# A change to a kernel

A Trainium2 kernel in Tile. Each change is traced through the code before it is run; then its result is given, and at the end why.

## The reference

~~~python
import jax, jax.numpy as jnp
from jax import lax
import numpy as np
D_MODEL = 1024
BATCH = 1
SEQ = 512
DEPTH = 1
CHUNK = 64
D_CONV = 512
CONV_WIDTH = 31
N_HEADS = 8
HEAD_DIM = 64
D_ATTN = N_HEADS * HEAD_DIM
D_MIX = D_CONV + D_ATTN
Q_BLOCK = 128
D_FF = 2816
EPS = 1e-6
N_IN = 2 * D_CONV + 3 * D_ATTN + N_HEADS
kernel_name = "hybrid_conv_fox_macaron_block"
def rms_norm(x, g):
    xf = x.astype(jnp.float32)
    y = xf * lax.rsqrt(jnp.mean(xf * xf, axis=-1, keepdims=True) + EPS)
    return (y * g.astype(jnp.float32)).astype(x.dtype)
def layer_norm(x, g, b):
    xf = x.astype(jnp.float32)
    mu = jnp.mean(xf, axis=-1, keepdims=True)
    xc = xf - mu
    y = xc * lax.rsqrt(jnp.mean(xc * xc, axis=-1, keepdims=True) + EPS)
    return (y * g.astype(jnp.float32) + b.astype(jnp.float32)).astype(x.dtype)
def swiglu_ffn(h, w13, w2):
    gate, up = jnp.split(h @ w13, 2, axis=-1)
    return (jax.nn.silu(gate) * up) @ w2
def conv_module(a, g, conv_w, conv_b, ln_g, ln_b):
    u = a * jax.nn.sigmoid(g)
    u_pad = jnp.pad(u, ((0, 0), (CONV_WIDTH - 1, 0), (0, 0)))
    y = lax.conv_general_dilated(
        u_pad, conv_w[:, None, :].astype(u.dtype), window_strides=(1,), padding="VALID",
        dimension_numbers=("NWC", "WIO", "NWC"), feature_group_count=D_CONV)
    y = y + conv_b.astype(y.dtype)
    y = layer_norm(y, ln_g, ln_b)
    return jax.nn.silu(y)
def forgetting_attention(q, k, v, f_logit):
    seq = q.shape[1]
    log_f = jax.nn.log_sigmoid(f_logit.astype(jnp.float32))
    cum = jnp.cumsum(log_f, axis=1).transpose(0, 2, 1)
    scale = HEAD_DIM ** -0.5
    outs = []
    for i in range(seq // Q_BLOCK):
        q0, q1 = i * Q_BLOCK, (i + 1) * Q_BLOCK
        qb, kb, vb = q[:, q0:q1], k[:, :q1], v[:, :q1]
        s = jnp.einsum("bqhd,bkhd->bhqk", qb, kb, preferred_element_type=jnp.float32) * scale
        s = s + cum[:, :, q0:q1, None] - cum[:, :, None, :q1]
        qpos = jnp.arange(q0, q1)
        kpos = jnp.arange(q1)
        s = jnp.where(kpos[None, :] <= qpos[:, None], s, -jnp.inf)
        p = jax.nn.softmax(s, axis=-1)
        outs.append(jnp.einsum("bhqk,bkhd->bqhd", p.astype(vb.dtype), vb))
    return jnp.concatenate(outs, axis=1)
def setup_inputs(seed: int = 0) -> dict:
    key = jax.random.key(seed)
    ks = jax.random.split(key, 24)
    f32 = jnp.float32
    def nrm(k, shape, scale):
        return jax.random.normal(k, shape, f32) * scale
    def gain(k, shape):
        return 1.0 + 0.05 * jax.random.normal(k, shape, f32)
    L = DEPTH
    return {
        "x": jax.random.normal(ks[0], (BATCH, SEQ, D_MODEL), f32),
        "ffn1_norm": gain(ks[1], (L, D_MODEL)),
        "ffn1_w13": nrm(ks[2], (L, D_MODEL, 2 * D_FF), D_MODEL ** -0.5),
        "ffn1_w2": nrm(ks[3], (L, D_FF, D_MODEL), D_FF ** -0.5),
        "mix_norm": gain(ks[4], (L, D_MODEL)),
        "w_in": nrm(ks[5], (L, D_MODEL, N_IN), D_MODEL ** -0.5),
        "conv_w": nrm(ks[6], (L, CONV_WIDTH, D_CONV), CONV_WIDTH ** -0.5),
        "conv_b": nrm(ks[7], (L, D_CONV), 0.02),
        "conv_ln_g": gain(ks[8], (L, D_CONV)),
        "conv_ln_b": nrm(ks[9], (L, D_CONV), 0.02),
        "forget_b": jax.random.uniform(ks[10], (L, N_HEADS), f32, minval=1.0, maxval=4.0),
        "out_norm_conv": gain(ks[11], (L, D_CONV)),
        "out_norm_attn": gain(ks[12], (L, D_ATTN)),
        "w_out": nrm(ks[13], (L, D_MIX, D_MODEL), D_MIX ** -0.5),
        "ffn2_norm": gain(ks[14], (L, D_MODEL)),
        "ffn2_w13": nrm(ks[15], (L, D_MODEL, 2 * D_FF), D_MODEL ** -0.5),
        "ffn2_w2": nrm(ks[16], (L, D_FF, D_MODEL), D_FF ** -0.5),
        "final_norm": gain(ks[17], (D_MODEL,)),
    }
def reference(x, ffn1_norm, ffn1_w13, ffn1_w2, mix_norm, w_in, conv_w, conv_b, conv_ln_g,
              conv_ln_b, forget_b, out_norm_conv, out_norm_attn, w_out, ffn2_norm, ffn2_w13,
              ffn2_w2, final_norm):
    bsz, seq, _ = x.shape
    splits = [D_CONV, 2 * D_CONV, 2 * D_CONV + D_ATTN, 2 * D_CONV + 2 * D_ATTN,
              2 * D_CONV + 3 * D_ATTN]
    for l in range(DEPTH):
        x = x + 0.5 * swiglu_ffn(rms_norm(x, ffn1_norm[l]), ffn1_w13[l], ffn1_w2[l])
        h = rms_norm(x, mix_norm[l])
        proj = h @ w_in[l]
        a, g, q, k, v, fl = jnp.split(proj, splits, axis=-1)
        y_conv = conv_module(a, g, conv_w[l], conv_b[l], conv_ln_g[l], conv_ln_b[l])
        heads = (bsz, seq, N_HEADS, HEAD_DIM)
        y_attn = forgetting_attention(q.reshape(heads), k.reshape(heads), v.reshape(heads),
                                      fl + forget_b[l].astype(fl.dtype))
        y_attn = y_attn.reshape(bsz, seq, D_ATTN)
        y = jnp.concatenate([rms_norm(y_conv, out_norm_conv[l]),
                             rms_norm(y_attn, out_norm_attn[l])], axis=-1)
        x = x + y @ w_out[l]
        x = x + 0.5 * swiglu_ffn(rms_norm(x, ffn2_norm[l]), ffn2_w13[l], ffn2_w2[l])
    return rms_norm(x, final_norm)
_drawn_inputs = setup_inputs
def setup_inputs(seed=0):
    import zlib
    import numpy as np
    out = dict(_drawn_inputs(seed))
    spreads = {}
    factors = {'conv_b': 2.867, 'conv_ln_b': 5.665, 'ffn2_norm': 3.948}
    for name, (base, spread) in spreads.items():
        noise = np.random.default_rng([zlib.crc32(name.encode()), seed]).standard_normal(out[name].shape)
        drawn = base * np.exp(spread * noise) if base else spread * noise
        out[name] = __import__('jax').numpy.asarray(drawn.astype(out[name].dtype))
    for name, factor in factors.items():
        out[name] = (out[name] * factor).astype(out[name].dtype)
    return out
~~~

## The kernel

This version passes the check below. Parts that the changes do not touch are left out, as marked.

~~~python
from contextlib import ExitStack, contextmanager
import numpy as np
import concourse.bass as bass
import concourse.tile as tile
from concourse import mybir
from concourse._compat import with_exitstack
F32 = mybir.dt.float32
F32R = mybir.dt.float32r
BF16 = mybir.dt.bfloat16
AF = mybir.ActivationFunctionType
ALU = mybir.AluOpType
AX = mybir.AxisListType
P = 128
T = 512
D = 1024
KD = D // P
FF = 2816
NJ = FF // P
HALF = NJ // 2
DC = 512
NC = DC // P
TAPS = 31
H = 8
HD = 64
NT = T // P
VC = 260
EPS = 1e-6
BIG = 1e30
ORDER = "c0 c1 c2 c3 v a0 a1 n a2 a3 w0 w1 w2 w3"
EARLY = 2
PIECE = 2
WARM = 10
DVE_CONV = (1, 3)
STACK = (2, 3)
STORES = {1: 0, 4: 2, 7: 5}
LOADS, SPLITS, MISC, PT = 3, 2, 1, 1
BUFS = {"ew": 3, "sm": 4, "sq": 2, "pT": 4}
SEM = 0.15
COPY, ACT = 0.05, 0.07
PENALTY = 40.0
URGENT_IN, URGENT_STATS, URGENT_V, URGENT_LF, URGENT_LN, URGENT_END = 20.0, 200.0, 200.0, 200.0, 200.0, 200.0
URGENT_Q, URGENT_OUT, URGENT = 3.0, 3.0, 50.0
G_FFN1, G_MIX, G_FFN2, G_FINAL, G_OC, G_OA, G_LNG, G_LNB, G_CB = 0, 8, 16, 24, 32, 36, 40, 44, 48
G_CW = 52
G_FB = G_CW + NC * TAPS
N_G = G_FB + H
def f32(ap):
    return ap.bitcast(F32)
class View:
    _bytes = np.empty(0, np.uint8)
    def __init__(self, buf, steps, at):
        self.buf, self.steps, self.at = buf, steps, at
    def __getitem__(self, key):
        return View(self.buf, self.steps + [lambda ap: ap[key]], self.at[key])
    def bitcast(self, dt):
        return View(self.buf, self.steps + [lambda ap: ap.bitcast(dt)], self.at)
    def spread(self, n):
        return View(self.buf, self.steps + [lambda ap: ap.to_broadcast([n, T])], self.at)
    def ap(self):
        if self.buf.tile is None:
            self.buf.tile = self.buf.make()
        ap = self.buf.tile[:]
        for step in self.steps:
            ap = step(ap)
        return ap
    def region(self):
        row = self.buf.row
        p0, f0 = divmod(self.at.__array_interface__["data"][0] - self.buf.base, row)
        p1, f1 = p0 + self.at.shape[0], f0 + 1
        for n, st in zip(self.at.shape[1:], self.at.strides[1:]):
            f1 += (n - 1) * st
        return p0, p1, f0, f1
    @property
    def n(self):
        return self.at[0].size
class Buf:
    def __init__(self, make, dt, slots):
        self.make, self.dt, self.slots, self.tile = make, dt, slots, None
        self.uses, self.left = [], 0
class Slots:
    def __init__(self, n):
        self.free, self.queue = [0.0] * n, []
class Op:
    def __init__(self, engine):
        self.engine, self.emits, self.cost, self.table = engine, [], 0.0, None
        self.before, self.after, self.bufs = {}, [], []
        self.rank, self.waits, self.start, self.end, self.follows = 0.0, 0, 0.0, None, None
class Plan:
    SEM, SAME = SEM, {"V": 0.13, "S": 0.1, "G": 0.13, "PE": 0.0, "Q": 0.0}
    SWITCH = 1.3
    def __init__(self, tc):
        self.tc, self.ops, self.tags, self.joined, self.urgency = tc, [], {}, None, 0.0
    def tile(self, pool, shape, dt, tag, name, bufs=1):
        slots = self.tags.setdefault((id(pool), tag), Slots(bufs))
        buf = Buf(lambda: pool.tile(shape, dt, tag=tag, name=name, bufs=bufs), dt, slots)
        slots.queue.append(buf)
        size = int(np.prod(shape))
        if View._bytes.size < size:
            View._bytes = np.empty(size, np.uint8)
        at = View._bytes[:size].reshape(shape)
        buf.base, buf.row = at.__array_interface__["data"][0], size // shape[0]
        buf.keep = at
        return View(buf, [], at)
    def engine(self, name, target):
        return Engine(self, name, target)
    @contextmanager
    def urgent(self, by):
        before, self.urgency = self.urgency, by if self.urgency == 0.0 else self.urgency
        yield
        self.urgency = before
    def join(self, engine, follows=None):
        self.joined = None
        if engine is not None:
            self.joined = Op(engine)
            self.joined.follows = follows
        return self.joined
    def record(self, engine, target, method, args, kwargs):
        op = self.joined
        if op is None:
            op = Op(engine)
        if not op.emits:
            self.ops.append(op)
            op.rank = op.urgent = self.urgency
        out = kwargs.get("out", args[0] if args else None)
        writes = [out, kwargs.get("accum_out")]
        if method == "tensor_tensor_reduce":
            writes.append(args[-1])
        writes = [w for w in writes if isinstance(w, View)]
        reads = [v for v in list(args) + list(kwargs.values())
                 if isinstance(v, View) and not any(v is w for w in writes)]
        for views, is_write in ((reads, False), (writes, True)):
            for v in views:
                p0, p1, f0, f1 = v.region()
                kept = []
                for use in v.buf.uses:
                    o, w, a0, a1, b0, b1 = use
                    if (is_write or w) and a0 < p1 and p0 < a1 and b0 < f1 and f0 < b1:
                        if o is not op:
                            op.before[id(o)] = o
                        if is_write and p0 <= a0 and a1 <= p1 and f0 <= b0 and b1 <= f1:
                            continue
                    kept.append(use)
                kept.append((op, is_write, p0, p1, f0, f1))
                v.buf.uses = kept
                if v.buf not in op.bufs:
                    op.bufs.append(v.buf)
        cost, table = self.price(engine, method, args, kwargs, out)
        op.cost += cost
        op.table = table or op.table
        def emit():
            real = [a.ap() if isinstance(a, View) else a for a in args]
            kw = {k: a.ap() if isinstance(a, View) else a for k, a in kwargs.items()}
            ins = getattr(target, method)(*real, **kw)
            self.tc.stamp_issue_order_token(ins.ins, engine)
        op.emits.append(emit)
    def price(self, engine, method, args, kwargs, out):
        n = out.n if isinstance(out, View) else 512
        if engine == "PE":
            dt = args[1].buf.dt
            passes = 4 if dt == F32 and method == "matmul" else 2 if dt == F32 else 1
            part = args[1].at[0].size / P if method == "matmul" else 1
            return 0.003 + n * passes / 2400.0 * max(part, 0.25), None
# ... lines 163 to 177 left out
    def schedule(self):
        ops = self.ops
        for i, op in enumerate(ops):
            op.index = i
            for o in op.before.values():
                o.after.append(op)
            op.waits = len(op.before)
            for b in op.bufs:
                b.left += 1
# ... lines 187 to 194 left out
        ready = {e: [] for e in engines}
        table = None
        held = set()
        for op in ops:
            if not op.waits:
                ready[op.engine].append(op)
        order = []
        def earliest(op):
# ... lines 203 to 208 left out
            for b in op.bufs:
                if id(b) not in held:
                    if b.slots.queue[0] is not b or not b.slots.free:
                        return None
                    t = max(t, min(b.slots.free))
            return t
        while len(order) < len(ops):
            best = None
            for e in engines:
                pick = None
                for op in ready[e]:
                    t = earliest(op)
                    if t is None:
                        continue
                    t = max(t, clock[e])
                    rank = op.rank
                    if op.table is not None and op.table != table:
                        rank -= PENALTY
                    key = (t, -rank, op.index)
                    if pick is None or key < pick[0]:
                        pick = (key, t, op)
                if pick and (best is None or pick[1] < best[1]):
                    best = pick
            _, t, op = best
            e = op.engine
            ready[e].remove(op)
            cost = op.cost
            if op.table is not None and op.table != table:
                table = op.table
                cost += self.SWITCH
            op.start, op.end = t, t + cost
            clock[e] = op.end
            order.append(op)
            for b in op.bufs:
                if id(b) not in held:
                    held.add(id(b))
                    b.slots.queue.pop(0)
                    b.slots.free.remove(min(b.slots.free))
                b.left -= 1
                if b.left == 0:
                    b.slots.free.append(max(u[0].end for u in b.uses if u[0].end is not None) + self.SEM)
            for o in op.after:
                o.waits -= 1
                if o.waits == 0:
                    ready[o.engine].append(o)
        return order
    def run(self):
        order = self.schedule()
        for op in order:
            for emit in op.emits:
                emit()
class Engine:
    def __init__(self, plan, name, target):
        self.plan, self.name, self.target = plan, name, target
    def __getattr__(self, method):
        return lambda *args, **kwargs: self.plan.record(self.name, self.target, method, args, kwargs)
@with_exitstack
def block_kernel(ctx: ExitStack, tc, x_d, w13a, w2a, wag, wvf, wqk, wo, w13b, w2b, par_d, out_d):
    nc = tc.nc
    plan = Plan(tc)
    V, S, PE = plan.engine("V", nc.vector), plan.engine("S", nc.scalar), plan.engine("PE", nc.tensor)
    G, Q = plan.engine("G", nc.gpsimd), plan.engine("Q", nc.sync)
    sb = ctx.enter_context(tc.tile_pool(name="sb", bufs=1))
    pp = ctx.enter_context(tc.tile_pool(name="pp", bufs=1, space=bass.MemoryType.PSUM))
    dr = ctx.enter_context(tc.tile_pool(name="dr", bufs=1, space=bass.MemoryType.DRAM))
    def tile_(shape, tag, name, bufs=1, dt=F32):
        return plan.tile(sb, shape, dt, tag, name, bufs)
    def bank(tag, name, bufs=1):
        return plan.tile(pp, [P, T], F32, tag, name, bufs)
    def product_bank(name):
        return bank("mm", name, 3)
    def slot(n, name, dt=F32):
        return tile_([P, T], f"r{n}", name, 1, dt)
    par = tile_([P, N_G], "par", "par")
    with plan.urgent(6000.0):
        Q.dma_start(out=par, in_=par_d)
    x_all = tile_([P, KD, T], "x", "x")
    xs = [x_all[:, k] for k in range(KD)]
    ones = tile_([P, P], "ones", "ones")
    G.memset(ones, 1.0)
    warm = bank("cv", "warm")
    for i in range(WARM):
        PE.matmul(warm[:, :P], ones, ones, start=True, stop=True)
    mean = tile_([P, 32], "mean", "mean")
    G.memset(mean, 1.0 / DC)
    eps = tile_([P, 1], "eps", "eps")
    G.memset(eps, EPS)
    scrap = tile_([P, 1], "scrap", "scrap")
    with plan.urgent(6000.0):
        S.activation(scrap, eps, AF.Sqrt)
    ident = tile_([P, P], "ident", "ident")
    G.affine_select(out=ident, in_=ones, pattern=[[-1, P]], compare_op=ALU.is_equal, fill=0.0,
                    base=0, channel_multiplier=1)
    ident16 = tile_([P, P], "ident16", "ident16", 1, BF16)
    G.affine_select(out=ident16, in_=ones, pattern=[[-1, P]], compare_op=ALU.is_equal, fill=0.0,
                    base=0, channel_multiplier=1)
    sel = tile_([P, NT, P], "sel", "sel")
    G.memset(sel, 0.0)
    mask16 = tile_([P, P], "mask16", "mask16", 1, BF16)
    G.affine_select(out=mask16, in_=sel[:, 0], pattern=[[-1, P]], compare_op=ALU.is_ge, fill=BIG,
                    base=0, channel_multiplier=1)
    for g in range(NT):
        G.memset(sel[32 * g:32 * g + 1, g], 1.0)
    units = []
    for w13, w2 in ((w13a, w2a), (w13b, w2b)):
        for half in range(2):
            units += [(w13, NJ * half + i, KD, P) for i in range(NJ)]
            units += [(w2, KD * half + i, HALF, P) for i in range(KD)]
        if w13 is w13a:
            for piece in ORDER.split():
                n = int(piece[1:] or 0)
                units += {"c": [(wag, 2 * n, KD, P), (wag, 2 * n + 1, KD, P)],
                          "v": [(wvf, i, KD // 2, VC) for i in range(4)],
                          "a": [(wqk, 2 * n, KD, P), (wqk, 2 * n + 1, KD, P)],
                          "n": [], "w": [(wo, 2 * n, KD, P), (wo, 2 * n + 1, KD, P)]}[piece[0]]
    taken = [0]
    def unit():
        i = taken[0]
        taken[0] += 1
        src, idx, k, c = units[i]
        raw = tile_([P, k, c], "raw", f"raw{i}", LOADS)
        hi = tile_([P, k, c], "whi", f"whi{i}", SPLITS, F32R)
        lo = tile_([P, k, c], "wlo", f"wlo{i}", SPLITS, F32R)
        load_and_split(i, raw, hi, lo, 0, k)
        return hi, lo
    def load_and_split(i, raw, hi, lo, a, b):
        src, _, k, _ = units[i]
        Q.dma_start(out=raw[:, a:b], in_=src[units[i][1]].rearrange("p (k c) -> p k c", k=k)[:, a:b])
        S.copy(hi[:, a:b], raw[:, a:b])
        V.tensor_sub(lo[:, a:b], raw[:, a:b], f32(hi[:, a:b]))
    xh = [tile_([P, T], f"xh{k}", f"xh{k}", 1, F32R) for k in range(KD)]
    xl = [tile_([P, T], f"xl{k}", f"xl{k}", 1, F32R) for k in range(KD)]
    def split(hi, lo, src, gain):
        S.activation(hi, src, AF.Copy, scale=gain)
        V.scalar_tensor_tensor(lo, src, gain, f32(hi), ALU.mult, ALU.subtract)
    def split_x(k, g):
        split(xh[k], xl[k], xs[k], par[:, g + k:g + k + 1])
    class Stats:
        def __init__(self, name, n, tag="sq", tokens=T, place=("misc", MISC)):
            self.name, self.n, self.i, self.tag = name, n, 0, tag
            self.acc, self.parts = None, []
            self.w, self.place = tokens // NT, place
        def square(self, src, engine=S):
            sq = tile_([P, T], self.tag, f"sq_{self.name}{self.i}", BUFS[self.tag])[:, :NT * self.w]
            with plan.urgent(URGENT_STATS):
                if engine is S:
                    S.activation(sq, src, AF.Square)
                else:
                    engine.tensor_tensor(sq, src, src, ALU.mult)
            self.i += 1
            return sq
        def add(self, src, engine=V):
            if self.acc is None:
                self.acc = tile_([P, T], "ssq", f"ssq_{self.name}", 2)
                S.activation(self.acc, src, AF.Square)
            else:
                sq = self.square(src)
                with plan.urgent(URGENT_STATS):
                    engine.tensor_add(self.acc, self.acc, sq)
        def sum(self, piece, last, weight=None):
            w = self.w
            if not self.parts:
                self.ps = bank(self.place[0], f"ssq_{self.name}", self.place[1])
            self.parts.append(piece)
            with plan.urgent(URGENT_STATS):
                plan.join("PE")
                for g in range(NT):
                    PE.matmul(self.ps[32 * g:32 * (g + 1), :w], (ones if weight is None else weight)[:, :32],
                              piece[:, g * w:(g + 1) * w], start=len(self.parts) == 1, stop=last)
                plan.join(None)
        def spread(self, c):
            w = self.w
            pb = bank(self.place[0], f"rb_{self.name}", self.place[1])[:, :NT * w]
            plan.join("PE")
            for g in range(NT):
                PE.matmul(pb[:, g * w:(g + 1) * w], sel[:, g], c, start=True, stop=True)
            plan.join(None)
            return pb
        def rstd(self, keep=True):
            if self.acc is not None:
                self.sum(self.acc, True)
            w = self.w
            with plan.urgent(URGENT_STATS):
                c = self.compact = tile_([P, P], "rc", f"rc_{self.name}", 2)[:, :w]
                S.activation(c, self.ps[:, :w], AF.Sqrt, bias=eps, scale=1.0 / self.n)
                V.reciprocal(c, c)
                pb = self.spread(c)
                if not keep:
                    return pb
                r = tile_([P, T], "rstd", f"rstd_{self.name}", 2)
                S.copy(r, pb)
            return r
    stream = []
    def in_turn(step):
        for o in stream:
            step.before[id(o)] = o
    def product(ps, w, ah, al):
        hi, lo = w
        n = len(ah)
        first = None
        for k in range(n):
            step = plan.join("PE", first)
            if first is None:
                first = step
                if taken[0] > 3 or ready == []:
                    in_turn(step)
            PE.matmul(ps, hi[:, k], ah[k], start=k == 0, stop=False)
            PE.matmul(ps, hi[:, k], al[k], start=False, stop=False)
            PE.matmul(ps, lo[:, k], ah[k], start=False, stop=k == n - 1)
            plan.join(None)
        stream[:] = [step]
    def ffn(name, stats, g_next):
        rstd = None
        nstats = None
        for half in range(2):
            ah, al = [], []
            for j in range(HALF):
                pg, pu = (bank("s", f"{name}{n}{half}_{j}", 2) if name == "f1" and half == 0 and j == 1
                          else product_bank(f"{name}{n}{half}_{j}") for n in "gu")
                product(pg, unit(), xh, xl)
                if rstd is None:
                    rstd = stats.rstd()
                gn, un = (tile_([P, T], "ew", f"{name}{n}{half}_{j}", BUFS["ew"]) for n in ("gn", "un"))
                V.tensor_mul(gn, pg, rstd)
                S.activation(gn, gn, AF.Silu)
                product(pu, unit(), xh, xl)
                V.tensor_mul(un, pu, rstd)
                V.tensor_mul(un, un, gn)
                h = slot(2 * j, f"{name}ah{half}_{j}", F32R)
                l = slot(2 * j + 1, f"{name}al{half}_{j}", F32R)
                S.copy(h, un)
                V.tensor_sub(l, un, f32(h))
                ah.append(h)
                al.append(l)
            if half == 1:
                nstats = Stats(f"{name}n", D)
            for d in range(KD if half == 0 or g_next is not None else KD - 2):
                po = product_bank(f"{name}o{half}_{d}")
                product(po, unit(), ah, al)
                V.scalar_tensor_tensor(xs[d], po, 0.5, xs[d], ALU.mult, ALU.add)
                if half == 1:
                    if g_next is not None:
                        split_x(d, g_next)
                    if d < KD - 1:
                        nstats.add(xs[d])
                    else:
                        nstats.sum(nstats.square(xs[d]), False)
        if g_next is not None:
            return nstats
        acc = nstats.acc
        S.activation(scrap, acc[:, 0:1], AF.Sqrt)
        ws = [unit(), unit()]
        for part in range(2):
            ts = slice(part * (T // 2), (part + 1) * (T // 2))
            st = Stats(f"out{part}", D, tokens=T // 2, place=(("misc", MISC), ("s", 2))[part])
            st.sum(acc[:, ts], False)
            for d, w in ((KD - 2, ws[0]), (KD - 1, ws[1])):
                po = product_bank(f"{name}o{d}_{part}")[:, :T // 2]
                product(po, w, [a[:, ts] for a in ah], [a[:, ts] for a in al])
                with plan.urgent(URGENT_END):
                    V.scalar_tensor_tensor(xs[d][:, ts], po, 0.5, xs[d][:, ts], ALU.mult, ALU.add)
                    st.sum(st.square(xs[d][:, ts]), d == KD - 1)
            with plan.urgent(URGENT_END):
                r = st.rstd(False)
                for k in range(KD):
                    V.scalar_tensor_tensor(xs[k][:, ts], xs[k][:, ts], par[:, G_FINAL + k:G_FINAL + k + 1],
                                           r, ALU.mult, ALU.mult)
                    if k in STORES:
                        a = STORES[k]
                        Q.dma_start(out=out_d[:, a:k + 1, ts], in_=x_all[:, a:k + 1, ts])
    st = Stats("in", D)
    early = []
    for i in range(EARLY):
        early.append([tile_([P, KD, P], "raw", f"raw{i}", LOADS)]
                     + [tile_([P, KD, P], f"w{n}", f"w{n}{i}", SPLITS, F32R) for n in ("hi", "lo")])
    for k in range(KD):
        if k % PIECE == 0:
            for i in range(EARLY):
                with plan.urgent(5000.0 - 100 * k - 10 * i):
                    load_and_split(i, *early[i], k, k + PIECE)
        with plan.urgent(4950.0 - 100 * k):
            Q.dma_start(out=xs[k], in_=x_d[:, k, :])
            at_split = len(plan.ops)
            split_x(k, G_FFN1)
    ready = [e[1:] for e in early]
    raw = tile_([P, KD, P], "raw", f"raw{EARLY}", LOADS)
    w = tile_([P, 2, KD, P], "vt", f"w{EARLY}", 1, F32R)
    load_and_split(EARLY, raw, w[:, 0], w[:, 1], 0, KD)
    ready.append([w[:, 0], w[:, 1]])
    taken[0] = EARLY + 1
    last_split = plan.ops[at_split]
    for k in range(KD):
        first = len(plan.ops)
        with plan.urgent(URGENT_IN):
            st.add(xs[k])
        plan.ops[first].before[id(last_split)] = last_split
    later_unit = unit
    def unit():
        return ready.pop(0) if ready else later_unit()
    st = ffn("f1", st, G_MIX)
    one = slot(20, "one")
    G.memset(one, 1.0)
    conv = {}
    mix = {}
    def conv_tile(i):
        pg, pa = product_bank(f"pg{i}"), product_bank(f"pa{i}")
        product(pg, unit(), xh, xl)
        if not mix:
            mix["rstd"] = st.rstd()
        rstd = mix["rstd"]
        gn, an = tile_([P, T], "ew", f"gn{i}", BUFS["ew"]), tile_([P, T], "ew", f"an{i}", BUFS["ew"])
        V.tensor_mul(gn, pg, rstd)
        S.activation(gn, gn, AF.Sigmoid)
        product(pa, unit(), xh, xl)
        V.tensor_mul(an, pa, rstd)
        u = tile_([P, TAPS - 1 + T], f"u{i}", f"u{i}")
        G.memset(u[:, :TAPS - 1], 0.0)
        V.tensor_mul(u[:, TAPS - 1:], an, gn)
        acc = slot(16 + i, f"acc{i}")
        a = bank("cv", f"conv{i}") if i in DVE_CONV else acc
        for j in range(TAPS):
            w = par[:, G_CW + i * TAPS + j:G_CW + i * TAPS + j + 1]
            bias = par[:, G_CB + i:G_CB + i + 1]
            if i in DVE_CONV and j == 0:
                V.tensor_scalar(a, u[:, 0:T], w, bias, ALU.mult, ALU.add)
            elif i in DVE_CONV:
                V.scalar_tensor_tensor(a, u[:, j:j + T], w, a, ALU.mult, ALU.add)
            elif j == 0:
                S.activation(a, u[:, 0:T], AF.Identity, scale=w, bias=bias)
            else:
                t = tile_([P, T], "tap", f"tap{i}_{j}", 2)
                S.activation(t, u[:, j:j + T], AF.Copy, scale=w)
                G.tensor_add(a, a, t)
        if a is not acc:
            S.copy(acc, a)
        plan.urgency = 0.0
        conv[i] = acc
    vt = tile_([P, NT, H * HD], "vt", "vt")
    zf = tile_([P, NT, H], "zf", "zf")
    cum = []
    def values():
        plan.urgency = URGENT_V
        pr = bank("misc", "pr", MISC)
        PE.transpose(pr[:, :P], st.compact, ident)
        rcol = tile_([P, NT], "rcol", "rcol")
        V.tensor_copy(rcol, pr[:, 0:P:32])
        plan.urgency = 0.0
        for c in range(2):
            pv = [product_bank(f"pv{c}_{t}") if t < 2 else bank("s", f"pv{c}_{t}", 2) for t in range(NT)]
            for kh in range(2):
                hi, lo = unit()
                for t in range(NT):
                    ts_ = slice(t * P, (t + 1) * P)
                    o = pv[t][:, :VC]
                    head = None
                    for k in range(KD // 2):
                        kk = kh * (KD // 2) + k
                        step = plan.join("PE", head)
                        if head is None:
                            head = step
                            in_turn(step)
                        PE.matmul(o, xh[kk][:, ts_], hi[:, k], start=kk == 0, stop=False)
                        PE.matmul(o, xh[kk][:, ts_], lo[:, k], start=False, stop=False)
                        PE.matmul(o, xl[kk][:, ts_], hi[:, k], start=False, stop=kk == KD - 1)
                        plan.join(None)
                    stream[:] = [step]
            plan.urgency = URGENT_V
            for t in range(NT):
                rc = rcol[:, t:t + 1]
                S.activation(vt[:, t, 4 * HD * c:4 * HD * (c + 1)], pv[t][:, :4 * HD], AF.Copy, scale=rc)
                V.scalar_tensor_tensor(zf[:, t, 4 * c:4 * c + 4], pv[t][:, 4 * HD:VC], rc,
                                       par[:, G_FB + 4 * c:G_FB + 4 * c + 4], ALU.mult, ALU.add)
            plan.urgency = 0.0
        plan.urgency = URGENT_LF
        lf, e1, e2, e3 = (tile_([P, NT, H], n, n) for n in ("lf", "e1", "e2", "e3"))
        ps = plan.tile(pp, [P, 16, NT, H], F32, "pt", "e", PT)
        p1, p2, p3, p4 = (ps[:, n] for n in range(4))
        V.scalar_tensor_tensor(e1, zf, -1.0, zf, ALU.mult, ALU.min)
        S.activation(p1, e1, AF.Exp)
        plan.join("V")
        V.tensor_scalar(p2, p1, 2.0, None, ALU.add)
        V.reciprocal(e2, p2)
        V.tensor_mul(p3, p1, e2)
        V.tensor_mul(e1, p1, e2)
        V.tensor_mul(p4, p3, e1)
        V.tensor_scalar(e3, p4, 1.0 / 17.0, None, ALU.mult)
        for n in (15, 13, 11, 9, 7, 5, 3):
            V.scalar_tensor_tensor(e3, e3, 1.0 / n, p4, ALU.add, ALU.mult)
        V.scalar_tensor_tensor(e3, e3, 1.0, p3, ALU.add, ALU.mult)
        V.tensor_scalar(p2, zf, 0.0, None, ALU.min)
        V.scalar_tensor_tensor(lf, e3, -2.0, p2, ALU.mult, ALU.add)
        plan.join(None)
        for g in range(2):
            lfs = tile_([P, NT, P], "ew", f"lfs{g}", BUFS["ew"])
            G.memset(lfs, 0.0)
            V.tensor_copy(lfs[:, :, 0::32], lf[:, :, 4 * g:4 * g + 4])
            pc = bank("misc", f"pc{g}", MISC)
            plan.join("PE")
            for t in range(NT):
# ... lines 608 to 611 left out
            rows = plan.tile(dr, [4, T], F32, f"cum{g}", f"cumd{g}")
# ... lines 613 to 615 left out
        plan.urgency = 0.0
    yh, yl = [None] * 8, [None] * 8
    attn_stats = Stats("attn", DC, "sm")
    def attention(i):
        rstd = mix["rstd"]
        plan.urgency = URGENT_Q
        ps = product_bank(f"pq{i}")
# ... lines 623 to 627 left out
            qn = tile_([P, T], "ew", f"qn{i}", BUFS["ew"])
# ... lines 629 to 638 left out
        ps = product_bank(f"pk{i}")
# ... lines 640 to 653 left out
        plan.urgency = URGENT
        ck = []
        for b in range(2):
            h = 2 * i + b
            ck.append(tile_([P, T], "ck", f"ck{h}", 2))
            with plan.urgent(500.0):
                Q.dma_start(out=ck[b], in_=cum[h // 4][h % 4:h % 4 + 1, :].spread(P))
        po = bank("misc", f"po{i}", MISC) if i == 0 else bank("cv", f"po{i}")
        for q in range(NT):
            L = (q + 1) * P
# ... lines 664 to 674 left out
                s = tile_([P, T], "sm", f"sm{h}_{q}", BUFS["sm"])[:, :L]
# ... lines 676 to 686 left out
                pT.append(tile_([P, T], "pT", f"pT{h}_{q}", BUFS["pT"])[:, :L])
# ... lines 688 to 702 left out
        plan.urgency = 0.0
# ... lines 704 to 715 left out
        stats = Stats("conv", DC)
# ... lines 717 to 724 left out
    def w_out(part, d, w, r):
        ps = product_bank(f"wo{part}{d}")
        product(ps, [o[:, 4 * (d % 2):4 * (d % 2) + 4] for o in w], yh[4 * part:4 * part + 4],
                yl[4 * part:4 * part + 4])
        plan.urgency = URGENT_OUT
        t = tile_([P, T], "ew", f"t{part}{d}", BUFS["ew"])
        V.tensor_mul(t, ps, r)
        V.tensor_add(xs[d], xs[d], t)
        plan.urgency = 0.0
        if part == 1:
            split_x(d, G_FFN2)
            st2.sum(st2.square(xs[d]), d == KD - 1)
    st2 = Stats("f2in", D)
    for piece in ORDER.split():
# ... lines 739 to 759 left out
def kernel(x, ffn1_norm, ffn1_w13, ffn1_w2, mix_norm, w_in, conv_w, conv_b, conv_ln_g, conv_ln_b,
# ... lines 761 to 765 left out
    def feat(v):
        return np.asarray(v).reshape(-1, P).T
    def columns(w, k=KD):
        return c(w.reshape(k, P, -1, P).transpose(2, 1, 0, 3)).reshape(-1, P, k * P)
    def up(w):
        return columns(np.asarray(w)[0].reshape(D, 2, NJ, P).transpose(0, 2, 1, 3).reshape(D, -1))
    def down(w):
        w = np.asarray(w)[0].reshape(2, HALF * P, D)
        return c(np.concatenate([columns(w[0], HALF), columns(w[1], HALF)], 0))
    wi = np.asarray(w_in)[0]
    def pairs(a, b):
        return columns(np.stack([wi[:, a:a + 512].reshape(D, 4, P), wi[:, b:b + 512].reshape(D, 4, P)],
                                2).reshape(D, -1))
# ... lines 779 to 794 left out
    args = [nc.dram_tensor(n, a.shape, mybir.dt.from_np(a.dtype), kind="ExternalInput").ap()
            for n, a in arrays.items()]
    args.append(nc.dram_tensor("out_d", (P, KD, T), F32, kind="ExternalOutput").ap())
# ... lines 798 to 803 left out
~~~

## The check

Each version is built for the chip and then run in the instruction-level simulator with its race detector on. The run must end, and the outputs must be finite and agree with the reference within bounds. A version can fail by a data race, a semaphore race, a deadlock, NaN or inf, wrong values, a read of memory that it has not written, or a refusal by the build. The simulator fills memory that was never written with NaN and refuses most reads of bytes that still belong to an earlier tile. Tile gives a tile its slot at its first write; tiles of one tag take their slots in the order in which the code first writes them, while other ready work may be reordered; a deadlock over slots is found when the kernel is built.

## Change 1, to the kernel above

~~~diff
--- before.py
+++ after.py
@@ -17,6 +17,8 @@
 FF = 2816
 NJ = FF // P
 HALF = NJ // 2
+GROUPS = (tuple(range(8)), tuple(range(11, 19)), (8, 9, 10, 19, 20, 21))
+TH = T // 2
 DC = 512
 NC = DC // P
 TAPS = 31
@@ -39,7 +41,7 @@
 COPY, ACT = 0.05, 0.07
 PENALTY = 40.0
 URGENT_IN, URGENT_STATS, URGENT_V, URGENT_LF, URGENT_LN, URGENT_END = 20.0, 200.0, 200.0, 200.0, 200.0, 200.0
-URGENT_Q, URGENT_OUT, URGENT = 3.0, 3.0, 50.0
+URGENT_Q, URGENT_OUT, URGENT, URGENT_X = 3.0, 3.0, 50.0, 50.0
 G_FFN1, G_MIX, G_FFN2, G_FINAL, G_OC, G_OA, G_LNG, G_LNB, G_CB = 0, 8, 16, 24, 32, 36, 40, 44, 48
 G_CW = 52
 G_FB = G_CW + NC * TAPS
@@ -54,6 +56,12 @@
         return View(self.buf, self.steps + [lambda ap: ap[key]], self.at[key])
     def bitcast(self, dt):
         return View(self.buf, self.steps + [lambda ap: ap.bitcast(dt)], self.at)
+    def split2(self):
+        return View(self.buf, self.steps + [lambda ap: ap.rearrange("p (a b) -> p a b", a=2)],
+                    self.at.reshape(self.at.shape[0], 2, -1))
+    def over(self, n):
+        return View(self.buf, self.steps + [lambda ap: ap.unsqueeze(1).to_broadcast([P, n, ap.shape[-1]])],
+                    self.at)
     def spread(self, n):
         return View(self.buf, self.steps + [lambda ap: ap.to_broadcast([n, T])], self.at)
     def ap(self):
@@ -311,31 +319,52 @@
         G.memset(sel[32 * g:32 * g + 1, g], 1.0)
     units = []
     for w13, w2 in ((w13a, w2a), (w13b, w2b)):
-        for half in range(2):
-            units += [(w13, NJ * half + i, KD, P) for i in range(NJ)]
-            units += [(w2, KD * half + i, HALF, P) for i in range(KD)]
+        ups = [[([(w13, 2 * j + n, 0, KD)], P) for j in js for n in range(2)] for js in GROUPS]
+        for g, js in enumerate(GROUPS):
+            units += ups[g][2 if g else 0:] + (ups[g + 1][:2] if g + 1 < len(GROUPS) else [])
+            for d in range(KD):
+                pieces = []
+                for j in js:
+                    half, k = divmod(j, HALF)
+                    if pieces and pieces[-1][1] == KD * half + d and pieces[-1][3] == k:
+                        pieces[-1][3] = k + 1
+                    else:
+                        pieces.append([w2, KD * half + d, k, k + 1])
+                units.append((pieces, P))
         if w13 is w13a:
             for piece in ORDER.split():
                 n = int(piece[1:] or 0)
-                units += {"c": [(wag, 2 * n, KD, P), (wag, 2 * n + 1, KD, P)],
-                          "v": [(wvf, i, KD // 2, VC) for i in range(4)],
-                          "a": [(wqk, 2 * n, KD, P), (wqk, 2 * n + 1, KD, P)],
-                          "n": [], "w": [(wo, 2 * n, KD, P), (wo, 2 * n + 1, KD, P)]}[piece[0]]
+                units += {"c": [([(wag, 2 * n + i, 0, KD)], P) for i in range(2)],
+                          "v": [([(wvf, i, 0, KD // 2)], VC) for i in range(4)],
+                          "a": [([(wqk, 2 * n + i, 0, KD)], P) for i in range(2)],
+                          "n": [], "w": [([(wo, 2 * n + i, 0, KD)], P) for i in range(2)]}[piece[0]]
     taken = [0]
-    def unit():
+    def load(pieces, c, raw, a=0):
+        for src, idx, k0, k1 in pieces:
+            Q.dma_start(out=raw[:, a:a + k1 - k0],
+                        in_=src[idx].rearrange("p (k c) -> p k c", c=c)[:, k0:k1])
+            a += k1 - k0
+    def raw_unit():
         i = taken[0]
         taken[0] += 1
-        src, idx, k, c = units[i]
-        raw = tile_([P, k, c], "raw", f"raw{i}", LOADS)
-        hi = tile_([P, k, c], "whi", f"whi{i}", SPLITS, F32R)
-        lo = tile_([P, k, c], "wlo", f"wlo{i}", SPLITS, F32R)
-        load_and_split(i, raw, hi, lo, 0, k)
+        pieces, c = units[i]
+        raw = tile_([P, sum(p[3] - p[2] for p in pieces), c], "raw", f"raw{i}", LOADS)
+        load(pieces, c, raw)
+        return raw
+    def cast(hi, lo, raw):
+        S.copy(hi, raw)
+        V.tensor_sub(lo, raw, f32(hi))
         return hi, lo
+    def unit(raw=None):
+        raw = raw or raw_unit()
+        shape, n = list(raw.at.shape), taken[0]
+        hi = tile_(shape, "whi", f"whi{n}", SPLITS, F32R)
+        lo = tile_(shape, "wlo", f"wlo{n}", SPLITS, F32R)
+        return cast(hi, lo, raw)
     def load_and_split(i, raw, hi, lo, a, b):
-        src, _, k, _ = units[i]
-        Q.dma_start(out=raw[:, a:b], in_=src[units[i][1]].rearrange("p (k c) -> p k c", k=k)[:, a:b])
-        S.copy(hi[:, a:b], raw[:, a:b])
-        V.tensor_sub(lo[:, a:b], raw[:, a:b], f32(hi[:, a:b]))
+        (src, idx, _, _), = units[i][0]
+        load([(src, idx, a, b)], P, raw, a)
+        cast(hi[:, a:b], lo[:, a:b], raw[:, a:b])
     xh = [tile_([P, T], f"xh{k}", f"xh{k}", 1, F32R) for k in range(KD)]
     xl = [tile_([P, T], f"xl{k}", f"xl{k}", 1, F32R) for k in range(KD)]
     def split(hi, lo, src, gain):
@@ -417,42 +446,129 @@
             PE.matmul(ps, lo[:, k], ah[k], start=False, stop=k == n - 1)
             plan.join(None)
         stream[:] = [step]
+    t1, t2 = slice(0, TH), slice(TH, T)
+    def blocks(name, u, place):
+        u1, u2 = u[:, 0], u[:, 1]
+        b11 = place("b11")
+        b2 = place("h2"), place("l2")
+        b1 = cast(b11[:, t1], b11[:, t2], u1[:, t1])
+        cast(*b2, u2)
+        r13, r24 = (tile_([P, T], "pT", f"{name}{n}", BUFS["pT"]) for n in ("r13", "r24"))
+        V.tensor_sub(r13[:, t1], u1[:, t2], u1[:, t1])
+        V.tensor_sub(r13[:, t2], u2[:, t2], u1[:, t2])
+        V.tensor_sub(r24[:, t1], u2[:, t2], r13[:, t1])
+        V.tensor_sub(r24[:, t2], u2[:, t1], r24[:, t1])
+        b13 = cast(place("h13"), place("l13"), r13)
+        b24 = cast(place("h24"), place("l24"), r24)
+        return {"B11": b1, "B21": [b[:, t1] for b in b2], "B22": [b[:, t2] for b in b2],
+                "T1": [b[:, t1] for b in b13], "T3": [b[:, t2] for b in b13],
+                "T2": [b[:, t1] for b in b24], "T4": [b[:, t2] for b in b24]}
+    def seven(name, d, hidden):
+        n = len(hidden)
+        top, low = raw_unit(), raw_unit()
+        a11, a12, a21, a22 = top[:, 0::2], top[:, 1::2], low[:, 0::2], low[:, 1::2]
+        whole = unit(top)
+        w = {"A11": [o[:, 0::2] for o in whole], "A12": [o[:, 1::2] for o in whole]}
+        shape = [P, n, P]
+        def form(what, tag, raw):
+            t = (tile_([P, 2, n, P], tag, f"{name}{what}{d}", 1, F32R) if what == "A22" else
+                 None)
+            h, l = (t[:, 0], t[:, 1]) if t is not None else \
+                (tile_(shape, tag[m], f"{name}{what}{m}{d}", 1, F32R) for m in range(2))
+            w[what] = cast(h, l, raw)
+        s1, s2, s3, s4 = (tile_(shape, "sm", f"{name}S{m}{d}", BUFS["sm"]) for m in range(4))
+        G.tensor_add(s1, a21, a22)
+        V.tensor_sub(s2, s1, a11)
+        form("S2", ("q00", "u0"), s2)
+        G.tensor_sub(s3, a11, a21)
+        form("S3", ("q01", "u1"), s3)
+        form("S1", ("q10", "u2"), s1)
+        V.tensor_sub(s4, a12, s2)
+        form("A22", "vt", a22)
+        form("S4", ("q11", "u3"), s4)
+        def seventh(ps, a, b):
+            parts = [h[b] for h in hidden]
+            product(ps, w[a], [p[0] for p in parts], [p[1] for p in parts])
+        p1, p6 = (bank("s", f"{name}{m}{d}", 2)[:, t1] for m in ("p1", "p6"))
+        p24, p73, p5 = (product_bank(f"{name}{m}{d}") if d // 2 % 2 == 0 else bank(tag, f"{name}{m}{d}")
+                        for m, tag in (("p24", "cv"), ("p73", "misc"), ("p5", "pt")))
+        x1, x2 = x_all[:, d:d + 2, t1], x_all[:, d:d + 2, t2]
+        sums = tile_([P, T], "ew", f"{name}u12{d}", BUFS["ew"])
+        u3 = tile_([P, TH], "u3", f"{name}u3{d}", 1)
+        seventh(p1, "A11", "B11")
+        with plan.urgent(URGENT_X):
+            S.copy(sums[:, t1], p1)
+        seventh(p24[:, t1], "A12", "B21")
+        seventh(p6, "S2", "T2")
+        with plan.urgent(URGENT_X):
+            V.tensor_add(sums[:, t2], p6, sums[:, t1])
+        seventh(p73[:, t1], "S3", "T3")
+        seventh(p5[:, t1], "S1", "T1")
+        with plan.urgent(URGENT_X):
+            V.tensor_add(u3, p5[:, t1], sums[:, t2])
+            V.scalar_tensor_tensor(x1, sums.split2(), 0.5, x1, ALU.mult, ALU.add)
+            V.scalar_tensor_tensor(x2, u3.over(2), 0.5, x2, ALU.mult, ALU.add)
+            V.scalar_tensor_tensor(x1[:, 1], p73[:, t1], 0.5, x1[:, 1], ALU.mult, ALU.add)
+        seventh(p24[:, t2], "A22", "T4")
+        with plan.urgent(URGENT_X):
+            V.scalar_tensor_tensor(x1, p24.split2(), 0.5, x1, ALU.mult, ALU.add)
+        seventh(p73[:, t2], "S4", "B22")
+        with plan.urgent(URGENT_X):
+            V.scalar_tensor_tensor(x2[:, 1], p73[:, t1], 0.5, x2[:, 1], ALU.mult, ALU.add)
+            V.scalar_tensor_tensor(x2[:, 0], p73[:, t2], 0.5, x2[:, 0], ALU.mult, ALU.add)
     def ffn(name, stats, g_next):
-        rstd = None
-        nstats = None
-        for half in range(2):
-            ah, al = [], []
-            for j in range(HALF):
-                pg, pu = (bank("s", f"{name}{n}{half}_{j}", 2) if name == "f1" and half == 0 and j == 1
-                          else product_bank(f"{name}{n}{half}_{j}") for n in "gu")
-                product(pg, unit(), xh, xl)
-                if rstd is None:
-                    rstd = stats.rstd()
-                gn, un = (tile_([P, T], "ew", f"{name}{n}{half}_{j}", BUFS["ew"]) for n in ("gn", "un"))
-                V.tensor_mul(gn, pg, rstd)
-                S.activation(gn, gn, AF.Silu)
-                product(pu, unit(), xh, xl)
-                V.tensor_mul(un, pu, rstd)
-                V.tensor_mul(un, un, gn)
-                h = slot(2 * j, f"{name}ah{half}_{j}", F32R)
-                l = slot(2 * j + 1, f"{name}al{half}_{j}", F32R)
-                S.copy(h, un)
-                V.tensor_sub(l, un, f32(h))
-                ah.append(h)
-                al.append(l)
-            if half == 1:
-                nstats = Stats(f"{name}n", D)
-            for d in range(KD if half == 0 or g_next is not None else KD - 2):
-                po = product_bank(f"{name}o{half}_{d}")
-                product(po, unit(), ah, al)
-                V.scalar_tensor_tensor(xs[d], po, 0.5, xs[d], ALU.mult, ALU.add)
-                if half == 1:
-                    if g_next is not None:
-                        split_x(d, g_next)
-                    if d < KD - 1:
-                        nstats.add(xs[d])
-                    else:
-                        nstats.sum(nstats.square(xs[d]), False)
+        state = {"rstd": None}
+        def hidden_tile(j, out):
+            pg, pu = (bank("s", f"{name}{n}{j}", 2) if name == "f1" and j == 1
+                      else product_bank(f"{name}{n}{j}") for n in "gu")
+            product(pg, unit(), xh, xl)
+            if state["rstd"] is None:
+                state["rstd"] = stats.rstd()
+            gn, un = (tile_([P, T], "ew", f"{name}{n}{j}", BUFS["ew"]) for n in ("gn", "un"))
+            V.tensor_mul(gn, pg, state["rstd"])
+            S.activation(gn, gn, AF.Silu)
+            product(pu, unit(), xh, xl)
+            V.tensor_mul(un, pu, state["rstd"])
+            V.tensor_mul(out, un, gn)
+        for g, js in enumerate(GROUPS):
+            last = g == len(GROUPS) - 1
+            used = [0]
+            def place(what):
+                i = used[0]
+                used[0] += 1
+                if i < 22:
+                    return slot(i, f"{name}{g}{what}{i}", F32R)
+                return tile_([P, T], ("tap", "k", "ck")[i % 3], f"{name}{g}{what}{i}", 2, F32R)
+            if g == 0:
+                u = tile_([P, 2, T], "uu", f"{name}u{js[0]}", 2)
+                hidden_tile(js[0], u[:, 0])
+            hidden = []
+            for i, j in enumerate(js):
+                if i:
+                    if i % 2 == 0:
+                        u = tile_([P, 2, T], "uu", f"{name}u{j}", 2)
+                    hidden_tile(j, u[:, i % 2])
+                if last:
+                    hidden.append(cast(place("ah"), place("al"), u[:, i % 2]))
+                elif i % 2:
+                    hidden.append(blocks(f"{name}{j}", u, place))
+            if not last:
+                u = tile_([P, 2, T], "uu", f"{name}u{GROUPS[g + 1][0]}", 2)
+                hidden_tile(GROUPS[g + 1][0], u[:, 0])
+                for d in range(0, KD, 2):
+                    seven(name, d, hidden)
+        nstats = Stats(f"{name}n", D)
+        ah, al = ([h[n] for h in hidden] for n in range(2))
+        for d in range(KD if g_next is not None else KD - 2):
+            po = product_bank(f"{name}o{d}")
+            product(po, unit(), ah, al)
+            V.scalar_tensor_tensor(xs[d], po, 0.5, xs[d], ALU.mult, ALU.add)
+            if g_next is not None:
+                split_x(d, g_next)
+            if d < KD - 1:
+                nstats.add(xs[d])
+            else:
+                nstats.sum(nstats.square(xs[d]), False)
         if g_next is not None:
             return nstats
         acc = nstats.acc
@@ -503,8 +619,8 @@
             st.add(xs[k])
         plan.ops[first].before[id(last_split)] = last_split
     later_unit = unit
-    def unit():
-        return ready.pop(0) if ready else later_unit()
+    def unit(raw=None):
+        return ready.pop(0) if ready else later_unit(raw)
     st = ffn("f1", st, G_MIX)
     one = slot(20, "one")
     G.memset(one, 1.0)
~~~

### Trace

1. The diff, in order.
 - `GROUPS` splits the 22 hidden tiles 8/8/6. `TH` is 256.
 - `URGENT_X` is a priority.
 - `View.split2` and `View.over` reshape or broadcast an operand.
 - `units` becomes (pieces, width). `load`, `raw_unit`, `cast`, `unit(raw)` and `load_and_split` are rewritten over tags `raw`, `whi`, `wlo`.
 - `blocks` makes token-half operands in tags `r0..r21`, `tap`, `k`, `ck`, with scratch in `pT`.
 - `seven` forms weights in `sm`, `q00..q11`, `u0..u3`, `vt`, and uses PSUM tags `s`, `mm`, `cv`, `misc`, `pt`.
 - `ffn` is rebuilt around groups with tag `uu`.
 - The `unit` wrapper gains `raw`.

2. Does the unit list match consumption? Group 0 lists 16 up units, then `ups[1][:2]`, then 8 down units. The code runs 8 hidden tiles (16 units), then `hidden_tile(GROUPS[g + 1][0], u[:, 0])` (2 units), then `seven` at d = 0, 2, 4, 6 with two `raw_unit()` each. Group 1 lists 14 + 2 + 8 and runs the same way. Group 2 lists 10 + 8; for f2 the last two are the `ws`. Counts agree. Group 2 pieces are k 8..11 of row d and 8..11 of row KD+d, giving raw [128, 6, 128]. `raw[:, a:a + k1 - k0]` fills 0..3 and 3..6, so every byte is written.

3. Early loads: `(src, idx, _, _), = units[i][0]` unpacks a list of one tuple. `load([(src, idx, a, b)], P, raw, a)` fills a..b. In `raw or raw_unit()` a `View` has neither `__bool__` nor `__len__`, so it is true. The wrapper would drop `raw` only while `ready` holds something; its three entries are gone by j = 1. Closed.

4. Is the algebra right? The rows of A are d and d+1, the columns the parity of j; the rows of B are u1 and u2, the columns the token halves. `r13` holds B12-B11 = T1 and B22-B12 = T3. `r24` holds B22-T1 = T2 and B21-T2, which is minus the usual T4. S1 = A21+A22, S2 = S1-A11, S3 = A11-A21, S4 = A12-S2.
 - `sums` is [P1, P1+P6]; `u3` is P1+P6+P5.
 - x1[:,0] gets P1+P2.
 - x1[:,1] gets P1+P6+P7, plus A22 times the negated T4. That is the usual minus P4.
 - x2[:,0] gets u3+P3 and x2[:,1] gets u3+P7.
 All four blocks are the Winograd form, each scaled by 0.5. The flipped sign is absorbed by the addition.

5. Do the operands exist under their names? B11 keeps hi in t1 and lo in t2 of one tile: `cast(b11[:, t1], b11[:, t2], u1[:, t1])`. B21/B22 are halves of `b2`; T1/T3 of `b13`; T2/T4 of `b24`. Every name that `seventh` asks for is in a dictionary. `form` fills S2, S3, S1, A22, S4; A11 and A12 come from `whole`. For group 0, `top[:, 0::2]` is [128, 4, 128], matching four pairs.

6. Slots of `place`: 7 per pair, 28 in all. i = 22..27 maps to k, ck, tap, k, ck, tap: two of each, with bufs 2, held through the fourth `seven`. The last group takes 12. It fits. The `k` tag's other use is in left-out attention lines and is not guessed at.

7. Does `u3` collide? `u3 = tile_([P, TH], "u3", ...)` has bufs 1, and `form("S4", ("q11", "u3"), s4)` puts S4's low part in the same tag first. So `u3` gets a slot only after the last S4 product, though the code writes its addition before that product. Is there a cycle? S4·B22 needs S4, B22 and p73[:, t2]. In the plan its region is disjoint from p73[:, t1], so the vector reads are no predecessor. The preceding A22·T4 product writes p24[:, t2], which waits on no use of `u3`. `in_turn` chains only PE steps. So PE finishes S4, the slot frees, and then the `u3` addition and the x2 steps run. `earliest` shows `return None` for a busy slot, and `schedule` goes on with other ready work.

8. Next trip, d = 2: the queue for `u3` is S4lo(0), u3(0), S4lo(2). S4lo(2) waits for the x2 update of d = 0, which waits only on p5, `sums` and the done S4 product. No loop at d = 2, 4, 6, nor in group 1. Emission follows this same order, so Tile sees the old tile's readers before the new tile's first write. The cost is time only.

9. Other tags in program order: `sm` creates s1..s4 and first writes them s1, s2, s3, s4, four slots. `s` is p1 then p6, two slots. At d = 0 and 4, p24, p73, p5 take three `mm` banks in write order; at d = 2 and 6 they take `cv`, `misc`, `pt`, one each. `uu` needs two at most. `vt` serves the EARLY unit, then A22, then values, then f2, one at a time.

10. PSUM flags: p24[:, t1] closes before p24[:, t2] opens with start=True. The Trainium skill (PSUM) says a first matmul clears the bank's bits, not its data, and nothing accumulates on t1 again, so t1 stays readable. PE writing p73[:, t2] while the vector engine reads t1 is the same bank of one tile; Tile serializes such accesses of two engines by bank, so no collision follows.

11. Operand rules: each vector instruction has at most one PSUM input (p6, p5, p24 or p73 against SBUF), which respects the Trainium skill's warning (PSUM) about a second one. GpSimd takes only SBUF (`a21`, `a22`, `a11`, s tiles). `split2` covers [128, 2, 256] with both halves written; `over` broadcasts along a free dimension. The bounding regions of x1 and x2 overlap, which only adds order.

12. Space: the largest raw/whi/wlo tile falls from 11·128·4 = 5632 to 4·260·4 = 4160 bytes, over 7 buffers: 10304 saved. `uu` adds 8192; `u3` lies within the conv tag of 2168. The sum shrinks, provided the q and k tags have their present sizes in left-out lines.

13. Numerics: hi/lo splitting is kept on the formed operands, so one Winograd level costs a few more roundings at near-fp32 size. Repeated tile names across groups (`f1S200`) are labels; the slots go by tag.

14. Weighing: no certain fault was found. The riskiest new access is the write of `u3` into the slot S4's low part occupies. It is closed by `seventh(p73[:, t2], "S4", "B22")` depending on nothing that follows `u3`. The remaining doubt lies in unseen tag sizes and in numerical margin. The forecast is a pass.

Verdict before the run: it passes the check (chance of passing: 80 in 100).

### Result

The version passed the check.

## Why change 1 passed

A near version gave wrong values:

~~~text
output 0 (1, 512, 1024): relative error 8.447e-01 (under 2e-2 is asked for); farthest at (0, 245, 676): 4.101197719573975 for -3.2203738689422607
~~~

From that version to this one:

~~~diff
--- before.py
+++ after.py
@@ -491,5 +491,6 @@
             product(ps, w[a], [p[0] for p in parts], [p[1] for p in parts])
         p1, p6 = (bank("s", f"{name}{m}{d}", 2)[:, t1] for m in ("p1", "p6"))
-        p24, p73, p5 = (product_bank(f"{name}{m}{d}") for m in ("p24", "p73", "p5"))
+        p24, p73, p5 = (product_bank(f"{name}{m}{d}") if d // 2 % 2 == 0 else bank(tag, f"{name}{m}{d}")
+                        for m, tag in (("p24", "cv"), ("p73", "misc"), ("p5", "pt")))
         x1, x2 = x_all[:, d:d + 2, t1], x_all[:, d:d + 2, t2]
         sums = tile_([P, T], "ew", f"{name}u12{d}", BUFS["ew"])
@@ -511,6 +512,5 @@
         seventh(p24[:, t2], "A22", "T4")
         with plan.urgent(URGENT_X):
-            V.scalar_tensor_tensor(x1[:, 0], p24[:, t1], 0.5, x1[:, 0], ALU.mult, ALU.add)
-            V.scalar_tensor_tensor(x1[:, 1], p24[:, t2], -0.5, x1[:, 1], ALU.mult, ALU.add)
+            V.scalar_tensor_tensor(x1, p24.split2(), 0.5, x1, ALU.mult, ALU.add)
         seventh(p73[:, t2], "S4", "B22")
         with plan.urgent(URGENT_X):
~~~

The place most easily broken is the sign of the fourth B form. `V.tensor_sub(r24[:, t2], u2[:, t1], r24[:, t1])` stores B21 - T2, the negative of Winograd's T4 = T2 - B21. C21 = P1 + P6 + P7 - A22·(T2 - B21), so the product with the stored form must be added. `V.scalar_tensor_tensor(x1, p24.split2(), 0.5, x1, ALU.mult, ALU.add)` adds it to row d+1, along with A12·B21 to row d.

The near version had the same products but `p24[:, t2], -0.5, x1[:, 1]`, which subtracts: each C21 block is off by twice half the product, finite and wrong. Its message is wrong values, relative error 8.447e-01. The farthest point, token 245, lies in `t1`, and channel 676 falls in block 5, an odd row, if features are blocked by 128 as `feat` does. That fits `x1[:, 1]`, though later layers spread the error, so the point is only likely evidence. The other difference, taking banks from `cv`, `misc` and `pt`, changes no value by the printed code; alone it was not run.

The rule comes from the code and the algebra.

The trace in hindsight. The forecast was right. Step 4 decided it: it found the stored form negated and the addition absorbing it, exactly where the near version failed.

Step 8 is false in "waits only on p5, `sums` and the done S4 product": the recorded bounding regions of `x1` and `x2` overlap, so the `x2` update also waits for the `x1` update with `sums`, an overlap step 11 itself notes. That adds no cycle.

Steps 6 and 12 rested partly on left-out lines for the `k` and `q` tags. The pass settles slots, space and the rounding of step 13 for this check; nothing was run on a chip.

To carry over. When a fast matrix scheme replaces plain products, expand each output block from the stored forms, signs included, and match it against the sign of the scalar in its accumulating line.
